# Two-layer transformer trunk with mixed attention and product-key expert retrieval

A Trainium2 kernel in Tile, and a series of changes to it. Each change is traced through the code, then its result is given.

For each of two layers `chain` runs a P stream of one 128-token block and an S stream of two through modulation, normalisation, four projections, attention, output projection and top-16 expert selection, and `experts` then runs over 128 expert chunks. The Python generators are interleaved by `run_tasks`, which always advances the task with the smallest accumulated cost, so those costs fix the order in which instructions are traced. TensorE writes PSUM banks from a few shared tags, ScalarE and VectorE evacuate them, SP and ACT issue the plain DMAs, and GpSimd gathers expert rows for P. Tile derives the waits for data from traced reads and writes, so a read is ordered only after writes traced before it, and a tile takes a slot of its tag at its first write.

## The inputs

The reference program's inputs, by name, type and shape:

~~~text
x_prompt: float32 [1, 128, 1024]
x_sample: float32 [1, 256, 1024]
cache_diff_k: float32 [1, 2, 128, 4, 2, 32]
cache_diff_v: float32 [1, 2, 128, 4, 64]
cache_gqa_k: float32 [1, 2, 128, 2, 64]
cache_gqa_v: float32 [1, 2, 128, 2, 64]
c: float32 [1, 1024]
c_ctx: float32 [1024]
ada_w: float32 [2, 1024, 6144]
ada_b: float32 [2, 6144]
norm1_g: float32 [2, 1024]
norm2_g: float32 [2, 1024]
w_in: float32 [2, 1024, 2048]
sgu_norm_g: float32 [2, 256]
sgu_w: float32 [2, 4, 128, 128]
sgu_b: float32 [2, 4, 128]
diff_lq1: float32 [2, 32]
diff_lk1: float32 [2, 32]
diff_lq2: float32 [2, 32]
diff_lk2: float32 [2, 32]
diff_subln_g: float32 [2, 64]
gqa_qnorm_g: float32 [2, 64]
gqa_knorm_g: float32 [2, 64]
w_out: float32 [2, 1024, 1024]
peer_wq: float32 [2, 1024, 1024]
peer_subkeys: float32 [2, 2, 128, 64]
peer_u: float32 [2, 16384, 1024]
peer_v: float32 [2, 16384, 1024]
final_g: float32 [1024]
~~~

## The kernel

This version passes the check below.

~~~python
import math
from contextlib import ExitStack
import concourse.bass as bass
import concourse.tile as tile
from concourse import mybir
from concourse.masks import make_identity
from concourse._compat import with_exitstack
F32 = mybir.dt.float32
BF16 = mybir.dt.bfloat16
F16 = mybir.dt.float16
F32R = mybir.dt.float32r
I32 = mybir.dt.int32
U32 = mybir.dt.uint32
AF = mybir.ActivationFunctionType
ALU = mybir.AluOpType
AX = mybir.AxisListType
D = 1024
KC = D // 128
DEPTH = 2
PAST = 128
NKEYS = 128
PH = 8
TOPK = 16
NSLOT = PH * TOPK
EPS = 1e-6
NEG = -3.0e38
DSCALE = 32 ** -0.5
GSCALE = 64 ** -0.5
GSC = 16384.0
NRAW, NHL, NG, NUG, NVG = 4, 6, 5, 2, 3
EARLY, SLOT_COST, ADA_COST, S_START = (36, 36), 4.0, 10.0, (40.0, 8.0)
CANDS = ((0, 1, 16, 0), (1, 1, 8, 16), (2, 2, 8, 24), (4, 4, 4, 40), (8, 8, 1, 56))
NROW = 256 + 64 + 64 + 64 + 4 * 32
HOOK = []
class Follow:
    def __init__(self, eng):
        self.eng, self.last = eng, None
    def __getattr__(self, name):
        f = getattr(self.eng, name)
        def g(*a, **k):
            self.last = f(*a, **k)
            for h in HOOK:
                h(self.last)
            return self.last
        return g
class Stream:
    def __init__(self, name, nb, row, blk0, past):
        self.name, self.nb, self.row, self.blk0, self.past = name, nb, row, blk0, past
        self.T = nb * 128
        self.NK = nb + (1 if past else 0)
        self.KT = self.NK * 128
@with_exitstack
def trunk_kernel(ctx, tc, xin, silu_c, wts, adab, ccol, crow, finalg, rope, ohc, io2, skt,
                 sgut, lkT, lv, ut, ug, vg, y, ck_d, cv_d, ck_g, cv_g):
    nc = tc.nc
    V, A, TE, SY, GP = nc.vector, nc.scalar, nc.tensor, nc.sync, nc.gpsimd
    cp = ctx.enter_context(tc.tile_pool(name="cp", bufs=1))
    pp = ctx.enter_context(tc.tile_pool(name="pp", bufs=1))
    sp = ctx.enter_context(tc.tile_pool(name="sp", bufs=2))
    gpool = ctx.enter_context(tc.tile_pool(name="gpool", bufs=1))
    sm = ctx.enter_context(tc.tile_pool(name="sm", bufs=4))
    dpool = ctx.enter_context(tc.tile_pool(name="dpool", bufs=2, space=bass.MemoryType.DRAM))
    V, TE, A, GP = Follow(V), Follow(TE), Follow(A), Follow(GP)
    cur = {}
    def bank(name):
        tag, n = cur["tags"][name]
        return cur["psum"].tile([128, 512], F32, tag=tag, name=name, bufs=n)
    def psum_phase(es, name, tags):
        cur["psum"] = es.enter_context(tc.tile_pool(name=name, bufs=1, space=bass.MemoryType.PSUM))
        cur["tags"] = {n: (t, k) for t, (k, names) in tags.items() for n in names}
    def evac(out, in_, scale=1.0):
        A.activation(out, in_, AF.Copy, scale=scale)
    ident = cp.tile([128, 128], F32, name="ident")
    make_identity(nc, ident)
    mhalf = cp.tile([128, 16], F32, name="mhalf")
    GP.memset(mhalf, -0.5)
    sT = cp.tile([128, KC, 32], F32, name="sT")
    SY.dma_start(sT, silu_c)
    A.activation(sT, sT, AF.Silu)
    rows16 = cp.tile([128, 2, 16, 16], F16, name="rows16")
    A.dma_start(rows16, ohc)
    c15 = cp.tile([128, NSLOT], U32, name="c15")
    GP.memset(c15, 15)
    ropet = cp.tile([128, 2, 96], F32, name="ropet")
    A.dma_start(ropet, rope)
    P = Stream("p", 1, 0, 0, False)
    S = Stream("s", 2, 1, 1, True)
    P.x = [xin[0]]
    S.x = [xin[1], xin[2]]
    def rstd_of(ss, n, width):
        r = sm.tile([128, 8], F32, name="rstd")
        r = r[:, 0:width]
        V.tensor_scalar(r, ss, 1.0 / n, EPS, op0=ALU.mult, op1=ALU.add)
        GP.tensor_tensor(r, r, mhalf[:, 0:width], op=ALU.pow)
        return r
    def transposes(cols):
        pt = bank("pt")
        for i, c in enumerate(cols):
            TE.transpose(pt[:, i * 128:(i + 1) * 128], c, ident)
        return pt
    class Layer:
        pass
    def new_layer(l):
        L = Layer()
        L.l = l
        L.lam_init = 0.8 - 0.6 * math.exp(-0.3 * l)
        L.modT = sp.tile([128, 4, KC, 2], F32, name="modT")
        L.cc = sp.tile([128, 20], F32, name="cc")
        A.dma_start(L.cc, ccol[l])
        L.grow = dpool.tile([2, 2, 128, 128], F32, name="grow")
        return L
    def ada_chunk(L, j, pieces):
        which, half = divmod(j, 2)
        ab = sm.tile([128, 128], F32, name="ab", bufs=2)
        A.dma_start(ab, adab[L.l, j])
        ps = bank("pada")
        k = 0
        for w in pieces:
            for kk in range(w.shape[1]):
                for q in range(4):
                    TE.matmul(ps[32 * q:32 * q + 32, 0:128], sT[:, k, :], w[:, kk, q * 128:(q + 1) * 128],
                              start=(k == 0), stop=(k == KC - 1), tile_position=(0, 32 * q))
                k += 1
        row = sm.tile([128, 128], F32, name="row", bufs=2)
        V.tensor_tensor(row, ps[:, 0:128], ab, op=ALU.add)
        if which in (2, 5):
            SY.dma_start(L.grow[which // 3, half], row)
            return
        pt = transposes([row])
        pv = pt[:, 0:128].rearrange("p (q r) -> p q r", r=32)[:, :, 0:2]
        m = {0: 0, 1: 1, 3: 2, 4: 3}[which]
        dst = L.modT[:, m, half * 4:(half + 1) * 4, :]
        if m % 2:
            g = L.cc[:, (m // 2) * 8 + half * 4:(m // 2) * 8 + half * 4 + 4]
            V.scalar_tensor_tensor(dst, pv, 1.0, g[:, :, None].to_broadcast([128, 4, 2]), op0=ALU.add, op1=ALU.mult)
        else:
            V.tensor_copy(dst, pv)
    def gate_half(L, which, half, row, gb):
        src = L.grow[which, half].rearrange("(q r) c -> q r c", r=32)[:, row, :]
        A.dma_start(gb.rearrange("p (q c) -> p q c", q=4), src[None].to_broadcast([128, 4, 128]))
    def gate_rows(L, which, row, gb):
        src = L.grow[which].rearrange("h (q r) c -> h q r c", r=32)[:, :, row, :]
        A.dma_start(gb.rearrange("p (h q c) -> p h q c", h=2, q=4), src[None].to_broadcast([128, 2, 4, 128]))
    class Retrieval:
        LAG = 4
        def __init__(self, l):
            self.l, self.n = l, 0
            self.dots, self.wgt = {}, {}
            self.acc = gpool.tile([128, D], F32, name="pacc")
        def gather(self, table, s, name, bufs):
            t = gpool.tile([128, D], F32, name=name, bufs=bufs)
            GP.indirect_dma_start(out=t, out_offset=None, in_=table[self.l],
                                  in_offset=bass.IndirectOffsetOnAxis(ap=P.ei[:, s:s + 1], axis=0))
            return t
        def slot_u(self, s):
            t = self.gather(ug, s, "ugt", NUG)
            if s % 4 == 0:
                self.d = sm.tile([128, 4], F32, name="dots")
            d = self.d
            V.scalar_tensor_tensor(t, t, 1.0, P.h2, op0=ALU.mult, op1=ALU.mult, accum_out=d[:, s % 4:s % 4 + 1])
            if s % 4 == 3:
                z = sm.tile([128, 4], F32, name="gz")
                V.tensor_tensor(z, d, d, op=ALU.mult)
                V.tensor_scalar(z, z, 0.044715, 1.0, op0=ALU.mult, op1=ALU.add)
                V.tensor_tensor(z, z, d, op=ALU.mult)
                A.activation(z, z, AF.Tanh, scale=math.sqrt(2.0 / math.pi))
                V.scalar_tensor_tensor(z, z, 1.0, d, op0=ALU.add, op1=ALU.mult)
                V.tensor_tensor(z, z, P.gate[:, s - 3:s + 1], op=ALU.mult)
                self.wgt[s // 4] = z
        def slot_v(self, s):
            t = self.gather(vg, s, "vgt", NVG)
            w = self.wgt[s // 4][:, s % 4:s % 4 + 1]
            if s == 0:
                V.tensor_scalar(self.acc, t, w, None, op0=ALU.mult)
            else:
                V.scalar_tensor_tensor(self.acc, t, w, self.acc, op0=ALU.mult, op1=ALU.add)
        def step(self):
            if self.n < NSLOT:
                self.slot_u(self.n)
            if self.LAG <= self.n < NSLOT + self.LAG:
                self.slot_v(self.n - self.LAG)
            self.n += 1
        def upto(self, n):
            while self.n < n:
                self.step()
    def chain(L, early_ada, Ln):
        l = L.l
        with ExitStack() as es:
            tp = es.enter_context(tc.tile_pool(name=f"tp{l}", bufs=1))
            psum_phase(es, f"pc{l}", {"sc": (3, ("sc", "pk")), "pt": (2, ("pt",)),
                                      "mm": (3, ("mm", "pm", "po", "pg", "pq", "pada"))})
            def s512(name="s512", w=512):
                t = tp.tile([128, 512], F32, tag="s512", name=name, bufs=8)
                return t[:, 0:w]
            def keysw(st, name):
                return tp.tile([128, st.KT], F32, tag="keys" + st.name, name=name, bufs=6 if st.past else 4)
            def wpiece(i, p, st, ll=l):
                t = tp.tile([128, 1024], F32, tag="w" + st.name, name="w", bufs=4 if st is P else 5)
                SY.dma_start(t, wts[ll, i, :, p * 1024:(p + 1) * 1024])
                return t
            def kpieces(i, st, ll=l):
                return [wpiece(i, p, st, ll).rearrange("p (k n) -> p k n", n=512) for p in range(4)]
            cr = tp.tile([128, NROW], F32, name="cr")
            A.dma_start(cr, crow[l].to_broadcast([128, NROW]))
            sgu = tp.tile([128, 4, 128], F32, name="sgu")
            A.dma_start(sgu, sgut[l])
            sk = tp.tile([128, 256], F32, name="sk")
            A.dma_start(sk, skt[l])
            lq = cr[:, 448:576].rearrange("p (a b d) -> p a b d", a=2, b=2)
            pr = sm.tile([128, 2, 32], F32, name="pr", bufs=1)
            V.tensor_tensor(pr, lq[:, :, 0, :], lq[:, :, 1, :], op=ALU.mult)
            sl_ = sm.tile([128, 2], F32, name="sl")
            V.tensor_reduce(sl_, pr, axis=AX.X, op=ALU.add)
            A.activation(sl_, sl_, AF.Exp)
            nlam = tp.tile([128, 1], F32, name="nlam")
            V.tensor_tensor(nlam, sl_[:, 1:2], sl_[:, 0:1], op=ALU.subtract)
            V.tensor_scalar(nlam, nlam, -L.lam_init, None, op0=ALU.add)
            subg = tp.tile([128, 64], F32, name="subg")
            V.tensor_scalar(subg, cr[:, 256:320], 1.0 - L.lam_init, None, op0=ALU.mult)
            def ada(M, js, cost):
                for j in js:
                    ada_chunk(M, j, kpieces(j, P, M.l))
                    yield cost
            def normed_T(st, n, hT, blocks):
                for b in blocks:
                    xn = st.xs[b]
                    ss = sm.tile([128, 1], F32, name="ss")
                    A.activation(s512("junk").bitcast(BF16), xn, AF.Square, accum_out=ss)
                    r = rstd_of(ss, D, 1)
                    V.tensor_scalar(xn, xn, r, None, op0=ALU.mult)
                    for g in range(2):
                        pt = transposes([xn[:, k * 128:(k + 1) * 128] for k in range(4 * g, 4 * g + 4)])
                        for q in range(4):
                            k = g * 4 + q
                            o = hT[:, k, b * 128:(b + 1) * 128]
                            i = pt[:, q * 128:(q + 1) * 128]
                            sca = L.modT[:, 2 * n + 1, k, st.row:st.row + 1]
                            shi = L.modT[:, 2 * n, k, st.row:st.row + 1]
                            if q % 2:
                                A.activation(o, i, AF.Identity, bias=shi, scale=sca)
                            else:
                                V.tensor_scalar(o, i, sca, shi, op0=ALU.mult, op1=ALU.add)
                    yield 4
            def mm_tok(st, hT, i, blocks=None):
                ws = kpieces(i, st)
                blocks = range(st.nb) if blocks is None else blocks
                pss = [bank("mm") for _ in blocks]
                for p in range(4):
                    for ps, b in zip(pss, blocks):
                        for kk in range(2):
                            k = 2 * p + kk
                            TE.matmul(ps, hT[:, k, b * 128:(b + 1) * 128], ws[p][:, kk, :],
                                      start=(k == 0), stop=(k == KC - 1))
                return pss
            def rope_to(out, x, nh, half, blk):
                o = out.rearrange("p (h x d) -> p h x d", x=2, d=half)
                i = x.rearrange("p (h x d) -> p h x d", x=2, d=half)
                c0 = 0 if half == 16 else 32
                cos = ropet[:, blk, c0:c0 + half][:, None, :].to_broadcast([128, nh, half])
                sin = ropet[:, blk, c0 + half:c0 + 2 * half][:, None, :].to_broadcast([128, nh, half])
                t = s512("ropt", nh * 2 * half)
                tv = t.rearrange("p (h x d) -> p h x d", x=2, d=half)
                V.tensor_tensor(tv[:, :, 0, :], i[:, :, 1, :], sin, op=ALU.mult)
                V.tensor_tensor(tv[:, :, 1, :], i[:, :, 0, :], sin, op=ALU.mult)
                V.tensor_tensor(o[:, :, 0, :], i[:, :, 0, :], cos, op=ALU.mult)
                V.tensor_tensor(o[:, :, 1, :], i[:, :, 1, :], cos, op=ALU.mult)
                V.tensor_tensor(o[:, :, 0, :], o[:, :, 0, :], tv[:, :, 0, :], op=ALU.subtract)
                V.tensor_tensor(o[:, :, 1, :], o[:, :, 1, :], tv[:, :, 1, :], op=ALU.add)
            def head_rstd(src, n):
                sq = s512("sq", n * 64)
                A.activation(sq, src, AF.Square)
                ss = sm.tile([128, 8], F32, name="ssq")
                V.tensor_reduce(ss[:, 0:n], sq.rearrange("p (h d) -> p h d", d=64), axis=AX.X, op=ALU.add)
                return rstd_of(ss[:, 0:n], 64, n)
            def qknorm(ps, n, gain, out):
                r = head_rstd(ps, n)
                ov = out.rearrange("p (h d) -> p h d", d=64)
                pv = ps.rearrange("p (h d) -> p h d", d=64)
                V.tensor_tensor(ov, pv, r[:, :, None].to_broadcast([128, n, 64]), op=ALU.mult)
                V.tensor_tensor(ov, ov, gain[:, None, :].to_broadcast([128, n, 64]), op=ALU.mult)
            def alloc_mix(st):
                n = st.name
                st.dqT = tp.tile([128, 2, st.T], F32, name=f"dqT{n}")
                st.dkT = tp.tile([128, 2, st.KT], F32, name=f"dkT{n}")
                st.gqT = tp.tile([128, 4, st.T], F32, name=f"gqT{n}")
                st.gkT = tp.tile([128, st.KT], F32, name=f"gkT{n}")
                st.v = tp.tile([128, st.NK, 384], F32, name=f"v{n}")
                st.mixT = tp.tile([128, KC, st.T], F32, name=f"mixT{n}")
                if st.past:
                    A.dma_start(st.dkT[:, :, st.T:], lkT[l, :, 0:2, :])
                    A.dma_start(st.gkT[:, st.T:], lkT[l, :, 2, :])
                    A.dma_start(st.v[:, st.nb, :], lv[l])
            def proj0(st, hT):
                pss = mm_tok(st, hT, 12)
                yield 7 * st.nb
                for b, ps in enumerate(pss):
                    ga = s512("ga")
                    A.activation(ga, ps, AF.Gelu_apprx_tanh)
                    sq = s512("sq", 256)
                    ss = sm.tile([128, 1], F32, name="ss")
                    A.activation(sq, ga[:, 256:512], AF.Square, accum_out=ss)
                    r = rstd_of(ss, 256, 1)
                    av = s512("av", 256)
                    V.scalar_tensor_tensor(av, ga[:, 256:512], r, cr[:, 0:256], op0=ALU.mult, op1=ALU.mult)
                    pm = bank("pm")
                    for g in range(4):
                        c0 = min(64 * g, 128)
                        TE.matmul(pm[:, g * 128:(g + 1) * 128], sgu[:, g, :], av[:, c0:c0 + 128], start=True, stop=True)
                    am = s512("am", 256)
                    for g in range(4):
                        c0 = 64 * g - min(64 * g, 128)
                        V.scalar_tensor_tensor(am[:, g * 64:(g + 1) * 64], pm[:, g * 128 + c0:g * 128 + c0 + 64],
                                               L.cc[:, 16 + g:17 + g], ga[:, g * 64:(g + 1) * 64],
                                               op0=ALU.add, op1=ALU.mult)
                    pt = transposes([am[:, 0:128], am[:, 128:256]])
                    evac(st.mixT[:, 0:2, b * 128:(b + 1) * 128], pt[:, 0:256].rearrange("p (a t) -> p a t", a=2))
                    yield 2
            def proj1(st, hT):
                pss = mm_tok(st, hT, 13)
                yield 7 * st.nb
                for b, ps in enumerate(pss):
                    dqk = s512("dqk")
                    if st.past:
                        rope_to(dqk, ps, 16, 16, b)
                    else:
                        A.activation(dqk, ps, AF.Copy)
                        SY.dma_start(ck_d[l], dqk[:, 256:512])
                    pt = transposes([dqk[:, i * 128:(i + 1) * 128] for i in range(4)])
                    sl = slice(b * 128, (b + 1) * 128)
                    A.activation(st.dqT[:, :, sl], pt[:, 0:256].rearrange("p (a t) -> p a t", a=2), AF.Copy, scale=DSCALE)
                    V.tensor_copy(st.dkT[:, :, sl], pt[:, 256:512].rearrange("p (a t) -> p a t", a=2))
                    yield 2
            def proj2(st, hT):
                pss = mm_tok(st, hT, 14)
                yield 7 * st.nb
                for b, ps in enumerate(pss):
                    A.activation(st.v[:, b, :], ps[:, 0:384], AF.Copy)
                    gk = s512("gk", 128)
                    qknorm(ps[:, 384:512], 2, cr[:, 384:448], gk)
                    if st.past:
                        gr = s512("gkr", 128)
                        rope_to(gr, gk, 2, 32, b)
                        gk = gr
                    else:
                        SY.dma_start(cv_d[l], st.v[:, 0, 0:256])
                        SY.dma_start(cv_g[l], st.v[:, 0, 256:384])
                        SY.dma_start(ck_g[l], gk)
                    pt = transposes([gk])
                    evac(st.gkT[:, b * 128:(b + 1) * 128], pt[:, 0:128])
                    yield 2
            def proj3(st, hT):
                pss = mm_tok(st, hT, 15)
                yield 7 * st.nb
                for b, ps in enumerate(pss):
                    gq = s512("gq")
                    qknorm(ps, 8, cr[:, 320:384], gq)
                    if st.past:
                        gr = s512("gqr")
                        rope_to(gr, gq, 8, 32, b)
                        gq = gr
                    pt = transposes([gq[:, i * 128:(i + 1) * 128] for i in range(4)])
                    evac(st.gqT[:, :, b * 128:(b + 1) * 128], pt.rearrange("p (a t) -> p a t", a=4), scale=GSCALE)
                    yield 2
            def softmax_exp(st, ps, e, sums):
                nm = sm.tile([128, 1], F32, name="nm")
                V.tensor_reduce(nm, ps[:, 0:st.KT], axis=AX.X, op=ALU.max, negate=True)
                A.activation(e, ps[:, 0:st.KT], AF.Exp, bias=nm, accum_out=sums)
            def wT_of(st, w):
                pt = transposes([w[:, k * 128:(k + 1) * 128] for k in range(st.NK)])
                wT = keysw(st, "wT")
                evac(wT[:, 0:st.KT], pt[:, 0:st.KT])
                return wT
            def diff_head(st, b, h, po):
                sl = slice(b * 128, (b + 1) * 128)
                es_ = []
                sums = sm.tile([128, 2], F32, name="sums")
                for x in range(2):
                    f = (2 * h + x) * 32
                    a, off = f // 128, f % 128
                    ps = bank("sc")
                    TE.matmul(ps[:, 0:st.KT], st.dqT[off:off + 32, a, sl], st.dkT[off:off + 32, a, :],
                              start=True, stop=True, tile_position=(off, 0))
                    e = keysw(st, "e")
                    softmax_exp(st, ps, e[:, 0:st.KT], sums[:, x:x + 1])
                    es_.append(e[:, 0:st.KT])
                    yield 0.6
                V.reciprocal(sums, sums)
                V.tensor_tensor(sums[:, 1:2], sums[:, 1:2], nlam, op=ALU.mult)
                V.tensor_scalar(es_[1], es_[1], sums[:, 1:2], None, op0=ALU.mult)
                V.scalar_tensor_tensor(es_[0], es_[0], sums[:, 0:1], es_[1], op0=ALU.mult, op1=ALU.add)
                yield 0.6
                wT = wT_of(st, es_[0])
                yield 0.6
                c0 = 128 * (h // 2)
                for k in range(st.NK):
                    TE.matmul(po[:, h * 128:(h + 1) * 128], wT[:, k * 128:(k + 1) * 128], st.v[:, k, c0:c0 + 128],
                              start=(k == 0), stop=(k == st.NK - 1))
                yield 0.6
            def diff_out(st, b, po):
                sl = slice(b * 128, (b + 1) * 128)
                pv = po.rearrange("p (a x y d) -> p a x y d", a=2, x=2, y=2)
                ob = s512("ob", 256)
                obv = ob.rearrange("p (h d) -> p h d", h=4)
                for h in range(4):
                    A.activation(obv[:, h, :], pv[:, h // 2, h % 2, h % 2, :], AF.Copy)
                r = head_rstd(ob, 4)
                for h in range(4):
                    V.scalar_tensor_tensor(obv[:, h, :], obv[:, h, :], r[:, h:h + 1], subg, op0=ALU.mult, op1=ALU.mult)
                pt = transposes([ob[:, 0:128], ob[:, 128:256]])
                evac(st.mixT[:, 2:4, sl], pt[:, 0:256].rearrange("p (a t) -> p a t", a=2))
            def gqa_head(st, b, h, po):
                sl = slice(b * 128, (b + 1) * 128)
                kv, a = divmod(h, 4)
                ps = bank("sc")
                TE.matmul(ps[:, 0:st.KT], st.gqT[kv * 64:kv * 64 + 64, a, sl], st.gkT[kv * 64:kv * 64 + 64, :],
                          start=True, stop=True, tile_position=(kv * 64, 0))
                e = keysw(st, "e")
                sums = sm.tile([128, 2], F32, name="sums")
                softmax_exp(st, ps, e, sums[:, 0:1])
                yield 0.6
                V.reciprocal(sums[:, 0:1], sums[:, 0:1])
                V.tensor_scalar(e, e, sums[:, 0:1], None, op0=ALU.mult)
                yield 0.6
                wT = wT_of(st, e)
                yield 0.6
                x, hp = h % 2, h // 2
                for k in range(st.NK):
                    TE.matmul(po[x * 64:x * 64 + 64, hp * 128:(hp + 1) * 128], st.v[:, k, 256 + kv * 64:256 + kv * 64 + 64],
                              wT[:, k * 128:(k + 1) * 128], start=(k == 0), stop=(k == st.NK - 1),
                              tile_position=(0, x * 64))
                yield 0.6
            def attention(st, b):
                sl = slice(b * 128, (b + 1) * 128)
                po = bank("po")
                yield from merge([diff_head(st, b, h, po) for h in range(4)], 3)
                diff_out(st, b, po)
                pg = bank("pg")
                yield from merge([gqa_head(st, b, h, pg) for h in range(8)], 3)
                evac(st.mixT[:, 4:8, sl], pg.rearrange("p (a t) -> p a t", a=4))
            def merge(gens, width):
                gens, live = list(gens), []
                while gens or live:
                    while gens and len(live) < width:
                        live.append(gens.pop(0))
                    for g in list(live):
                        cost = next(g, None)
                        if cost is None:
                            live.remove(g)
                        else:
                            yield cost
            tasks = []
            def spawn(g, at):
                tasks.append([at, len(tasks), g])
            def run_tasks():
                live = tasks
                while live:
                    t = min(live, key=lambda t: (t[0], t[1]))
                    cur["now"] = t[0]
                    cost = next(t[2], None)
                    if cost is None:
                        live.remove(t)
                    else:
                        t[0] += cost
            def load_x(st, b):
                t = tp.tile([128, D], F32, tag="x" + st.name, name="x", bufs=2 if st is P else 3)
                SY.dma_start(t, st.x[b])
                st.xs[b] = t
            def wout(st, b):
                load_x(st, b)
                x = st.xs[b]
                for half in range(2):
                    hs = slice(half * 512, (half + 1) * 512)
                    ps, = mm_tok(st, st.mixT, 16 + half, [b])
                    t = s512("wo")
                    gate_half(L, 0, half, st.row, t)
                    yield 7
                    V.tensor_tensor(t, ps, t, op=ALU.mult)
                    V.tensor_tensor(x[:, hs], x[:, hs], t, op=ALU.add)
                xd = dpool.tile([128, D], F32, name=f"x1{st.name}{b}")
                SY.dma_start(xd, x)
                st.x[b] = xd
            def peer_q(st, b, h2T, qT):
                sl = slice(b * 128, (b + 1) * 128)
                for h in range(PH):
                    yield 1.8
                    w = wpiece(18 + h // 4, h % 4, st).rearrange("p (k n) -> p k n", n=128)
                    ps = bank("pq")
                    for k in range(KC):
                        TE.matmul(ps[:, 0:128], w[:, k, :], h2T[:, k, sl], start=(k == 0), stop=(k == KC - 1))
                    evac(qT[:, h, :], ps[:, 0:128])
            def top16(src, sv, si, tmp):
                V.max(sv[:, 0:8], src)
                V.max_index(si[:, 0:8], sv[:, 0:8], src)
                V.match_replace(tmp, sv[:, 0:8], src, NEG)
                V.max(sv[:, 8:16], tmp)
                V.max_index(si[:, 8:16], sv[:, 8:16], tmp)
            def peer_topk(st, b, qT, gscale):
                alt = "01"[st.past and b == 0]
                sv = tp.tile([128, PH, 2, 16], F32, name="sv", tag="sv" + alt)
                si = tp.tile([128, PH, 2, 16], U32, name="si", tag="si" + alt)
                ts_ = tp.tile([128, PH, 16], F32, name="ts", tag="ts" + alt)
                ti = tp.tile([128, PH, 16], U32, name="ti", tag="ti" + alt)
                for h in range(PH):
                    yield 2
                    ps = bank("pk")
                    TE.matmul(ps[:, 0:256], qT[:, h, :], sk, start=True, stop=True)
                    for x in range(2):
                        top16(ps[:, x * 128:(x + 1) * 128], sv[:, h, x, :], si[:, h, x, :], s512("tmp", 128))
                yield 2
                cand = s512("cand").rearrange("p (h c) -> p h c", h=PH)
                for a0, na, nb, off in CANDS:
                    V.tensor_tensor(cand[:, :, off:off + na * nb].rearrange("p h (a b) -> p h a b", a=na),
                                    sv[:, :, 0, a0:a0 + na, None].to_broadcast([128, PH, na, nb]),
                                    sv[:, :, 1, None, 0:nb].to_broadcast([128, PH, na, nb]), op=ALU.add)
                for h in range(PH):
                    yield 0.7
                    top16(cand[:, h], ts_[:, h, :], ti[:, h, :], s512("tmp", 64))
                yield 2
                gate = tp.tile([128, PH, 16], F32, name="gate", tag="gate" + alt) if st.past else pp.tile([128, PH, 16], F32, name="gateP")
                V.tensor_tensor(gate, ts_, ts_[:, :, 0:1].to_broadcast([128, PH, 16]), op=ALU.subtract)
                A.activation(gate, gate, AF.Exp)
                gs = sm.tile([128, PH], F32, name="gs")
                V.tensor_reduce(gs, gate, axis=AX.X, op=ALU.add)
                V.reciprocal(gs, gs)
                V.tensor_scalar(gs, gs, gscale, None, op0=ALU.mult)
                V.tensor_tensor(gate, gate, gs[:, :, None].to_broadcast([128, PH, 16]), op=ALU.mult)
                pos = ti.rearrange("p h j -> p (h j)")
                pf = s512("pf", 128)
                V.tensor_copy(pf, pos)
                sh = s512("sh", 128)
                V.tensor_scalar(sh, pf, 56.0, 2.0, op0=ALU.is_ge, op1=ALU.mult)
                V.scalar_tensor_tensor(sh, pf, 40.0, sh, op0=ALU.is_ge, op1=ALU.add)
                shi = s512("shi", 128).bitcast(U32)
                V.scalar_tensor_tensor(shi, pf, 16.0, sh, op0=ALU.is_ge, op1=ALU.add)
                V.tensor_tensor(shi, c15, shi, op=ALU.logical_shift_right)
                V.tensor_tensor(shi, pos, shi, op=ALU.bitwise_and)
                key = s512("key", 128).bitcast(F16).rearrange("p (x n) -> p x n", x=2)
                V.tensor_copy(key[:, 0], pf)
                V.tensor_copy(key[:, 1], shi)
                val = s512("val", 128).bitcast(F16).rearrange("p (h x a) -> p h x a", h=PH, x=2)
                V.tensor_copy(val, si)
                V.tensor_tensor(val[:, :, 0, 1:16], si[:, :, 0, 1:16], si[:, :, 0, 0:15], op=ALU.subtract)
                eo = tp.tile([128, 2, NSLOT], F32, name="eo", tag="eo" + alt)
                for x in range(2):
                    for h0 in (0, 4):
                        hs = slice(h0, h0 + 4)
                        eq = s512("eq").bitcast(F16).rearrange("p (a n) -> p a n", a=16)
                        eqv = eq.rearrange("p a (h j) -> p a h j", h=4)
                        V.tensor_tensor(eqv, key[:, x, None, h0 * 16:h0 * 16 + 64].rearrange("p o (h j) -> p o h j", h=4)
                                        .to_broadcast([128, 16, 4, 16]),
                                        rows16[:, x, :, None, :].to_broadcast([128, 16, 4, 16]),
                                        op=ALU.is_equal if x else ALU.is_ge)
                        V.tensor_tensor(eqv, eqv, val[:, hs, x].rearrange("p h a -> p a h")[:, :, :, None]
                                        .to_broadcast([128, 16, 4, 16]), op=ALU.mult)
                        for w in (8, 4, 2):
                            V.tensor_tensor(eq[:, 0:w], eq[:, 0:w], eq[:, w:2 * w], op=ALU.add)
                        V.tensor_tensor(eo[:, x, h0 * 16:h0 * 16 + 64], eq[:, 0], eq[:, 1], op=ALU.add)
                yield 8
                return gate.rearrange("p a b -> p (a b)"), eo
            R = None
            R = Retrieval(l)
            def stream(st, ada_js):
                st.xs = {}
                for b in range(st.nb):
                    load_x(st, b)
                yield from ada(L, ada_js[0], 4)
                alloc_mix(st)
                hT = tp.tile([128, KC, st.T], F32, name=f"hT{st.name}")
                yield from normed_T(st, 0, hT, range(st.nb))
                for pj in (proj0, proj1, proj2, proj3):
                    yield from pj(st, hT)
                yield from ada(L, ada_js[1], 4)
                st.h2T = tp.tile([128, KC, st.T], F32, name=f"hT{st.name}")
                if st.past:
                    st.hh = pp.tile([128, KC, st.T], F32R, name="hh")
                    st.hl = pp.tile([128, KC, st.T], F32R, name="hl")
                    st.i12 = pp.tile([128, 2, st.T], F16, name="i12")
                    st.gg = pp.tile([128, 2, st.T], F16, name="gg")
                yield from block(st, 0, ada_js)
            def block(st, b, ada_js):
                sl = slice(b * 128, (b + 1) * 128)
                yield from attention(st, b)
                if b + 1 < st.nb:
                    spawn(block(st, b + 1, ada_js), cur["now"])
                yield from wout(st, b)
                yield from ada(L, ada_js[2], 4)
                yield from normed_T(st, 1, st.h2T, [b])
                qT = tp.tile([128, PH, 128], F32, name="qT", bufs=2)
                yield from peer_q(st, b, st.h2T, qT)
                yield from ada(L, ada_js[3], 4)
                if not st.past:
                    st.h2 = pp.tile([128, D], F32, name="h2")
                    for g in range(2):
                        pt = transposes([st.h2T[:, g * 4 + q, :] for q in range(4)])
                        evac(st.h2[:, g * 512:(g + 1) * 512], pt)
                    st.gate, eo = yield from peer_topk(st, 0, qT, 0.5)
                    ef = tp.tile([128, NSLOT], F32, name="ef")
                    V.scalar_tensor_tensor(ef, eo[:, 0], float(NKEYS), eo[:, 1], op0=ALU.mult, op1=ALU.add)
                    st.ei = pp.tile([128, NSLOT], I32, name="ei")
                    V.tensor_copy(st.ei, ef)
                    spawn(early(), cur["now"])
                    if Ln is not None:
                        spawn(ada(Ln, range(12), ADA_COST), cur["now"])
                    return
                A.activation(st.hh[:, :, sl], st.h2T[:, :, sl], AF.Copy)
                V.tensor_tensor(st.hl[:, :, sl], st.h2T[:, :, sl], st.hh.bitcast(F32)[:, :, sl], op=ALU.subtract)
                gate, eo = yield from peer_topk(st, b, qT, GSC)
                pt = transposes([eo[:, 0], eo[:, 1], gate])
                V.tensor_copy(st.i12[:, :, sl], pt[:, 0:256].rearrange("p (a t) -> p a t", a=2))
                V.tensor_copy(st.gg[:, 0, sl], pt[:, 256:384])
                V.tensor_tensor(st.gg[:, 1, sl], pt[:, 256:384], st.gg[:, 0, sl], op=ALU.subtract)
            def early():
                while R.n < EARLY[l]:
                    R.step()
                    yield SLOT_COST
            first = ((0, 1, 2, 3), (4, 5), (6, 7, 8, 9), (10, 11)) if early_ada else ((), (), (), ())
            spawn(stream(P, first), 0.0)
            spawn(stream(S, ((), (), (), ())), S_START[l])
            run_tasks()
            return R
    def experts(L, R):
        l = L.l
        last = l == DEPTH - 1
        with ExitStack() as es:
            bp = es.enter_context(tc.tile_pool(name=f"bp{l}", bufs=1))
            psum_phase(es, f"pb{l}", {"acc": (4, ("acc",)), "pP": (2, ("pP",)), "pG": (2, ("pG", "pada", "pt"))})
            ohio = bp.tile([128, 128, 16], F16, name="ohio")
            SY.dma_start(ohio, io2)
            def raw(src):
                t = bp.tile([128, 1024], F32, tag="raw", name="raw", bufs=NRAW)
                SY.dma_start(t, src)
                return t
            def split(src):
                hi = bp.tile([128, 1024], F32R, tag="hl", name="hi", bufs=NHL)
                A.activation(hi, src, AF.Copy)
                lo = bp.tile([128, 1024], F32R, tag="hl", name="lo", bufs=NHL)
                V.tensor_tensor(lo, src, hi.bitcast(F32), op=ALU.subtract)
                return hi, lo
            G = {}
            def g_chunk(half, t0):
                if t0 == 0:
                    for e in range(4):
                        G[half * 4 + e] = bp.tile([128, 16, S.T], F32, tag="G", name="G", bufs=NG)
                ts_ = slice(t0, t0 + 16)
                o2 = bp.tile([128, 128, 16], F16, name="o2", bufs=1)
                V.tensor_tensor(o2, ohio, S.i12[:, 1, None, ts_].to_broadcast([128, 128, 16]), op=ALU.is_equal)
                o1 = bp.tile([128, 64, 16], F16, name="o1", bufs=1)
                V.tensor_tensor(o1, ohio[:, half * 64:half * 64 + 64, :],
                                S.i12[:, 0, None, ts_].to_broadcast([128, 64, 16]), op=ALU.is_equal)
                rr = []
                for x in range(2):
                    r = bp.tile([128, 64, 16], F16, tag="r1", name="r1", bufs=3)
                    V.tensor_tensor(r, o1, S.gg[:, x, None, ts_].to_broadcast([128, 64, 16]), op=ALU.mult)
                    rr.append(r)
                for g in range(2):
                    ps = bank("pG")
                    pv = ps.rearrange("p (t i) -> p t i", t=8)
                    for t in range(8):
                        for x in range(2):
                            TE.matmul(pv[:, t, :], o2[:, :, g * 8 + t], rr[x][:, :, g * 8 + t], start=(x == 0), stop=(x == 1))
                    for e in range(4):
                        A.activation(G[half * 4 + e][:, :, t0 + g * 8:t0 + g * 8 + 8],
                                     pv[:, :, e * 16:(e + 1) * 16].rearrange("p t i -> p i t"), AF.Copy, scale=1.0 / GSC)
            acc = [bank("acc") for _ in range(4)]
            def upass(c, uh, ul):
                ps = bank("pP")
                n = 0
                for k in range(KC):
                    for a, b in ((uh, S.hh), (ul, S.hh), (uh, S.hl)):
                        TE.matmul(ps[:, 0:S.T], a[:, k * 128:(k + 1) * 128], b[:, k, :], start=(n == 0), stop=(n == 3 * KC - 1))
                        n += 1
                act = bp.tile([128, S.T], F32, name="act", bufs=2)
                A.activation(act, ps[:, 0:S.T], AF.Gelu_apprx_tanh)
                W = bp.tile([128, S.T], F32, name="W", bufs=2)
                V.tensor_tensor(W, act, G[c // 16][:, c % 16, :], op=ALU.mult)
                wh = bp.tile([128, S.T], F32R, name="wh", bufs=2)
                A.activation(wh, W, AF.Copy)
                wl = bp.tile([128, S.T], F32R, name="wl", bufs=2)
                V.tensor_tensor(wl, W, wh.bitcast(F32), op=ALU.subtract)
                return wh, wl
            def vpass(c, wh, wl, vh, vl):
                for tb in range(2):
                    for n, (a, b) in enumerate(((wh, vh), (wh, vl), (wl, vh))):
                        for half in range(2):
                            TE.matmul(acc[tb * 2 + half], a[:, tb * 128:(tb + 1) * 128], b[:, half * 512:(half + 1) * 512],
                                      start=(c == 0 and n == 0), stop=(c == NKEYS - 1 and n == 2))
            for t0 in range(0, S.T, 16):
                g_chunk(0, t0)
            prev = None
            for c in range(NKEYS + 1):
                if c < NKEYS:
                    u = split(raw(ut[l, c]))
                    v = split(raw(vg[l][c * 128:(c + 1) * 128, :]))
                    w = upass(c, *u)
                    if prev is not None:
                        vpass(*prev)
                    prev = (c, *w, *v)
                    if 48 <= c < 64:
                        g_chunk(1, (c - 48) * 16)
                    if not 48 <= c < 64:
                        k = c if c < 48 else c - 16
                        with tc.issue_after(V.last.ins):
                            R.upto(EARLY[l] + -(-(NSLOT + R.LAG - EARLY[l]) * (k + 1) // (NKEYS - 16)))
                if c == NKEYS:
                    vpass(*prev)
            def update(st, b, parts):
                gb = bp.tile([128, D], F32, tag="raw", name="gb", bufs=NRAW)
                gate_rows(L, 1, st.row, gb)
                x = bp.tile([128, D], F32, tag="raw", name="xr", bufs=NRAW)
                SY.dma_start(x, st.x[b])
                for src, hs in parts:
                    V.tensor_tensor(gb[:, hs], src, gb[:, hs], op=ALU.mult)
                V.tensor_tensor(x, x, gb, op=ALU.add)
                if not last:
                    xd = dpool.tile([128, D], F32, name=f"x2{st.name}{b}")
                    SY.dma_start(xd, x)
                    st.x[b] = xd
                    return
                fg = bp.tile([128, D], F32, tag="raw", name="fg", bufs=NRAW)
                A.dma_start(fg, finalg.to_broadcast([128, D]))
                ss = sm.tile([128, 1], F32, name="ss")
                A.activation(gb, x, AF.Square, accum_out=ss)
                r = rstd_of(ss, D, 1)
                V.scalar_tensor_tensor(gb, x, r, fg, op0=ALU.mult, op1=ALU.mult)
                SY.dma_start(y[st.blk0 + b], gb)
            h0, h1 = slice(0, 512), slice(512, 1024)
            for b in range(2):
                update(S, b, ((acc[2 * b], h0), (acc[2 * b + 1], h1)))
            update(P, 0, ((R.acc, slice(0, D)),))
    L = new_layer(0)
    for l in range(DEPTH):
        Ln = new_layer(l + 1) if l + 1 < DEPTH else None
        R = chain(L, l == 0, Ln)
        experts(L, R)
        L = Ln
def _layout(inputs):
    import numpy as np
    f = {k: np.asarray(v) for k, v in inputs.items()}
    f32 = np.float32
    a = {}
    a["xin"] = np.concatenate([f["x_prompt"].reshape(1, 128, D), f["x_sample"].reshape(2, 128, D)], 0)
    cs = np.stack([f["c_ctx"], f["c"][0]], -1)
    a["silu_c"] = np.concatenate([cs, np.zeros((D, 30), f32)], -1).reshape(KC, 128, 32).transpose(1, 0, 2)
    def chunks(w):
        n = w.shape[-1] // 512
        return w.reshape(DEPTH, KC, 128, n, 512).transpose(0, 3, 2, 1, 4).reshape(DEPTH, n, 128, KC * 512)
    w_in = f["w_in"]
    gq = w_in[:, :, 1280:1792].reshape(DEPTH, D, 8, 64)[:, :, [0, 4, 1, 5, 2, 6, 3, 7], :].reshape(DEPTH, D, 512)
    w_in = np.concatenate([w_in[:, :, 0:1280], w_in[:, :, 1920:2048], w_in[:, :, 1792:1920], gq], -1)
    wq = f["peer_wq"].reshape(DEPTH, KC, 128, 2, 4, 128).transpose(0, 3, 2, 4, 1, 5).reshape(DEPTH, 2, 128, KC * 512)
    a["wts"] = np.concatenate([chunks(f["ada_w"]), chunks(w_in), chunks(f["w_out"]), wq], 1)
    adab = np.zeros((DEPTH, 12, 4, 32, 128), f32)
    adab[:, :, :, 0:2, :] = f["ada_b"].reshape(DEPTH, 12, 4, 1, 128)
    a["adab"] = adab.reshape(DEPTH, 12, 128, 128)
    col = lambda w: w.reshape(DEPTH, -1, 128).transpose(0, 2, 1)
    a["ccol"] = np.concatenate([col(f["norm1_g"]), col(f["norm2_g"]), f["sgu_b"].transpose(0, 2, 1)], -1)
    a["crow"] = np.concatenate([f[k] for k in ("sgu_norm_g", "diff_subln_g", "gqa_qnorm_g", "gqa_knorm_g",
                                               "diff_lq1", "diff_lk1", "diff_lq2", "diff_lk2")],
                               -1).reshape(DEPTH, 1, NROW)
    a["finalg"] = f["final_g"].reshape(1, D)
    tabs = []
    for dim in (32, 64):
        row = np.repeat(np.arange(4, dtype=f32), 64)
        colp = np.tile(np.arange(64, dtype=f32), 4)
        q = dim // 4
        inv = (f32(10000.0) ** (-np.arange(q, dtype=f32) / f32(q))).astype(f32)
        ang = np.concatenate([row[:, None] * inv, colp[:, None] * inv], -1).astype(f32)
        tabs += [np.cos(ang).astype(f32), np.sin(ang).astype(f32)]
    a["rope"] = np.concatenate(tabs, -1).reshape(2, 128, 96).transpose(1, 0, 2)
    start = np.array([off + i * nb for _, na, nb, off in CANDS for i in range(na)])
    a["ohc"] = np.broadcast_to(np.stack([start, np.arange(16)])[None, :, :, None], (128, 2, 16, 16)).astype(np.float16)
    a["io2"] = np.broadcast_to(np.arange(128, dtype=np.float16)[None, :, None], (128, 128, 16))
    skt = np.zeros((DEPTH, 128, 256), f32)
    sk = f["peer_subkeys"]
    skt[:, 0:64, 0:128] = sk[:, 0].transpose(0, 2, 1)
    skt[:, 64:128, 128:256] = sk[:, 1].transpose(0, 2, 1)
    a["skt"] = skt
    a["sgut"] = f["sgu_w"].transpose(0, 3, 1, 2)
    dk = f["cache_diff_k"][0].reshape(DEPTH, 128, 2, 128).transpose(0, 3, 2, 1)
    gk = f["cache_gqa_k"][0].reshape(DEPTH, 128, 1, 128).transpose(0, 3, 2, 1)
    a["lkT"] = np.concatenate([dk, gk], 2)
    a["lv"] = np.concatenate([f["cache_diff_v"][0].reshape(DEPTH, 128, 256),
                              f["cache_gqa_v"][0].reshape(DEPTH, 128, 128)], -1)
    u = f["peer_u"]
    a["ut"] = u.reshape(DEPTH, NKEYS, 128, KC, 128).transpose(0, 1, 4, 3, 2).reshape(DEPTH, NKEYS, 128, D)
    for l in range(DEPTH):
        a[f"ug{l}"] = u[l]
        a[f"vg{l}"] = f["peer_v"][l]
    return {k: np.ascontiguousarray(v) for k, v in a.items()}
_OUTS = [("y", (3, 128, D)), ("ck_d", (DEPTH, 128, 256)), ("cv_d", (DEPTH, 128, 256)),
         ("ck_g", (DEPTH, 128, 128)), ("cv_g", (DEPTH, 128, 128))]
def kernel(**inputs):
    import concourse.bacc as _bacc
    from concourse.bass_utils import run_bass_kernel_spmd as _run
    nc = _bacc.Bacc("TRN2", target_bir_lowering=False, num_devices=1)
    arrays, args = {}, {}
    for name, arr in _layout(inputs).items():
        arrays[f"in_{name}"] = arr
        t = nc.dram_tensor(f"in_{name}", arr.shape, mybir.dt.from_np(arr.dtype), kind="ExternalInput").ap()
        args[name] = t
    for n in ("ug", "vg"):
        args[n] = [args.pop(f"{n}{l}") for l in range(DEPTH)]
    for name, shape in _OUTS:
        args[name] = nc.dram_tensor(f"out_{name}", shape, F32, kind="ExternalOutput").ap()
    with tile.TileContext(nc) as tc:
        trunk_kernel(tc, **args)
    r = _run(nc, [arrays], core_ids=[0]).results[0]
    y = r["out_y"]
    return (y[0:1].reshape(1, 128, D), y[1:3].reshape(1, 256, D),
            r["out_ck_d"].reshape(1, DEPTH, 128, 4, 2, 32), r["out_cv_d"].reshape(1, DEPTH, 128, 4, 64),
            r["out_ck_g"].reshape(1, DEPTH, 128, 2, 64), r["out_cv_g"].reshape(1, DEPTH, 128, 2, 64))
~~~

## The check

Each version is built for the chip and then run in the instruction-level simulator with its race detector on. The run must end, and the outputs must be finite and agree with the reference within bounds. A version can fail by a data race (a PSUM bank conflict among them), a semaphore race, a deadlock, NaN or inf, wrong values, a read of memory that it has not written, or a refusal by the build. The simulator fills memory that was never written with NaN and refuses most reads of bytes that still belong to an earlier tile. Tile gives a tile its slot at its first write; tiles of one tag take their slots in the order in which the code first writes them, while other ready work may be reordered; a deadlock over slots is found when the kernel is built.

## Change 1, to the kernel above

~~~diff
--- before.py
+++ after.py
@@ -157,7 +157,8 @@
             if s % 4 == 0:
                 self.d = sm.tile([128, 4], F32, name="dots")
             d = self.d
-            V.scalar_tensor_tensor(t, t, 1.0, P.h2, op0=ALU.mult, op1=ALU.mult, accum_out=d[:, s % 4:s % 4 + 1])
+            junk = gpool.tile([128, D], BF16, name="junk")
+            V.scalar_tensor_tensor(junk, t, 1.0, P.h2, op0=ALU.mult, op1=ALU.mult, accum_out=d[:, s % 4:s % 4 + 1])
             if s % 4 == 3:
                 z = sm.tile([128, 4], F32, name="gz")
                 V.tensor_tensor(z, d, d, op=ALU.mult)
@@ -190,10 +191,10 @@
             psum_phase(es, f"pc{l}", {"sc": (3, ("sc", "pk")), "pt": (2, ("pt",)),
                                       "mm": (3, ("mm", "pm", "po", "pg", "pq", "pada"))})
             def s512(name="s512", w=512):
-                t = tp.tile([128, 512], F32, tag="s512", name=name, bufs=8)
+                t = tp.tile([128, 512], F32, tag="s512", name=name, bufs=9)
                 return t[:, 0:w]
-            def keysw(st, name):
-                return tp.tile([128, st.KT], F32, tag="keys" + st.name, name=name, bufs=6 if st.past else 4)
+            def s384(name):
+                return tp.tile([128, 384], F32, tag="s384", name=name, bufs=6)
             def wpiece(i, p, st, ll=l):
                 t = tp.tile([128, 1024], F32, tag="w" + st.name, name="w", bufs=4 if st is P else 5)
                 SY.dma_start(t, wts[ll, i, :, p * 1024:(p + 1) * 1024])
@@ -367,7 +368,7 @@
                 A.activation(e, ps[:, 0:st.KT], AF.Exp, bias=nm, accum_out=sums)
             def wT_of(st, w):
                 pt = transposes([w[:, k * 128:(k + 1) * 128] for k in range(st.NK)])
-                wT = keysw(st, "wT")
+                wT = s384("wT")
                 evac(wT[:, 0:st.KT], pt[:, 0:st.KT])
                 return wT
             def diff_head(st, b, h, po):
@@ -380,7 +381,7 @@
                     ps = bank("sc")
                     TE.matmul(ps[:, 0:st.KT], st.dqT[off:off + 32, a, sl], st.dkT[off:off + 32, a, :],
                               start=True, stop=True, tile_position=(off, 0))
-                    e = keysw(st, "e")
+                    e = s384("e")
                     softmax_exp(st, ps, e[:, 0:st.KT], sums[:, x:x + 1])
                     es_.append(e[:, 0:st.KT])
                     yield 0.6
@@ -414,7 +415,7 @@
                 ps = bank("sc")
                 TE.matmul(ps[:, 0:st.KT], st.gqT[kv * 64:kv * 64 + 64, a, sl], st.gkT[kv * 64:kv * 64 + 64, :],
                           start=True, stop=True, tile_position=(kv * 64, 0))
-                e = keysw(st, "e")
+                e = s384("e")[:, 0:st.KT]
                 sums = sm.tile([128, 2], F32, name="sums")
                 softmax_exp(st, ps, e, sums[:, 0:1])
                 yield 0.6
@@ -495,11 +496,10 @@
                 V.max(sv[:, 8:16], tmp)
                 V.max_index(si[:, 8:16], sv[:, 8:16], tmp)
             def peer_topk(st, b, qT, gscale):
-                alt = "01"[st.past and b == 0]
-                sv = tp.tile([128, PH, 2, 16], F32, name="sv", tag="sv" + alt)
-                si = tp.tile([128, PH, 2, 16], U32, name="si", tag="si" + alt)
-                ts_ = tp.tile([128, PH, 16], F32, name="ts", tag="ts" + alt)
-                ti = tp.tile([128, PH, 16], U32, name="ti", tag="ti" + alt)
+                sv = tp.tile([128, PH, 2, 16], F32, name="sv")
+                si = tp.tile([128, PH, 2, 16], U32, name="si")
+                ts_ = tp.tile([128, PH, 16], F32, name="ts")
+                ti = tp.tile([128, PH, 16], U32, name="ti")
                 for h in range(PH):
                     yield 2
                     ps = bank("pk")
@@ -516,7 +516,7 @@
                     yield 0.7
                     top16(cand[:, h], ts_[:, h, :], ti[:, h, :], s512("tmp", 64))
                 yield 2
-                gate = tp.tile([128, PH, 16], F32, name="gate", tag="gate" + alt) if st.past else pp.tile([128, PH, 16], F32, name="gateP")
+                gate = tp.tile([128, PH, 16], F32, name="gate") if st.past else pp.tile([128, PH, 16], F32, name="gateP")
                 V.tensor_tensor(gate, ts_, ts_[:, :, 0:1].to_broadcast([128, PH, 16]), op=ALU.subtract)
                 A.activation(gate, gate, AF.Exp)
                 gs = sm.tile([128, PH], F32, name="gs")
@@ -540,22 +540,20 @@
                 val = s512("val", 128).bitcast(F16).rearrange("p (h x a) -> p h x a", h=PH, x=2)
                 V.tensor_copy(val, si)
                 V.tensor_tensor(val[:, :, 0, 1:16], si[:, :, 0, 1:16], si[:, :, 0, 0:15], op=ALU.subtract)
-                eo = tp.tile([128, 2, NSLOT], F32, name="eo", tag="eo" + alt)
+                eo = tp.tile([128, 2, NSLOT], F32, name="eo")
                 for x in range(2):
-                    for h0 in (0, 4):
-                        hs = slice(h0, h0 + 4)
-                        eq = s512("eq").bitcast(F16).rearrange("p (a n) -> p a n", a=16)
-                        eqv = eq.rearrange("p a (h j) -> p a h j", h=4)
-                        V.tensor_tensor(eqv, key[:, x, None, h0 * 16:h0 * 16 + 64].rearrange("p o (h j) -> p o h j", h=4)
-                                        .to_broadcast([128, 16, 4, 16]),
-                                        rows16[:, x, :, None, :].to_broadcast([128, 16, 4, 16]),
-                                        op=ALU.is_equal if x else ALU.is_ge)
-                        V.tensor_tensor(eqv, eqv, val[:, hs, x].rearrange("p h a -> p a h")[:, :, :, None]
-                                        .to_broadcast([128, 16, 4, 16]), op=ALU.mult)
-                        for w in (8, 4, 2):
-                            V.tensor_tensor(eq[:, 0:w], eq[:, 0:w], eq[:, w:2 * w], op=ALU.add)
-                        V.tensor_tensor(eo[:, x, h0 * 16:h0 * 16 + 64], eq[:, 0], eq[:, 1], op=ALU.add)
-                yield 8
+                    yield 2
+                    eq = tp.tile([128, 16, NSLOT], F16, name="eq")
+                    eqv = eq.rearrange("p a (h j) -> p a h j", h=PH)
+                    V.tensor_tensor(eqv, key[:, x, None, :].rearrange("p o (h j) -> p o h j", h=PH).to_broadcast([128, 16, PH, 16]),
+                                    rows16[:, x, :, None, :].to_broadcast([128, 16, PH, 16]),
+                                    op=ALU.is_equal if x else ALU.is_ge)
+                    V.tensor_tensor(eqv, eqv, val[:, :, x].rearrange("p h a -> p a h")[:, :, :, None].to_broadcast([128, 16, PH, 16]),
+                                    op=ALU.mult)
+                    yield 2
+                    for w in (8, 4, 2):
+                        V.tensor_tensor(eq[:, 0:w], eq[:, 0:w], eq[:, w:2 * w], op=ALU.add)
+                    V.tensor_tensor(eo[:, x], eq[:, 0], eq[:, 1], op=ALU.add)
                 return gate.rearrange("p a b -> p (a b)"), eo
             R = None
             R = Retrieval(l)
~~~

The change sends the `slot_u` product to a BF16 `junk` tile, puts both streams' attention tiles in one six-slot `s384` tag, and makes `peer_topk` use single-slot tags and a full-width `eq`. Two things are to be checked: whether interleaved heads can always obtain an `s384` slot without a circular wait, and whether interleaved `peer_topk` calls release `sv`, `si`, `eq` and `eo` without one.

A `diff_head` holds two `s384` tiles until its combine; `wT` is first written after the transposes that last read `es_[0]`. A `gqa_head` holds one. `merge` runs three heads, so one attention needs at most 6 of 6 slots. Attention lasts 52 yields of 0.6, or 31.2. In layer 0, P has it from 64 to 95.2, S block 0 from 120 and block 1 from 151.2; in layer 1, P from 40 to 71.2 and S from 88. None overlap.

In layer 0, P's `peer_topk` ends at 185.2, where `ef` reads `eo`; S block 0 first writes `sv` at 185.6. Block 1 writes `sv` and `si` at 216.8, after block 0's last `si` read at 209.2, and its `eq` comes at 242.4, after block 0 ends at 217.2. In layer 1, P ends at 137.2 and S starts at 153.6; block 1 starts at 184.8, after block 0's last `si` read at 177.2, and its `eq` comes at 210.4, after block 0 ends at 185.2. Code order thus satisfies every single-slot tag, so these tags close no circle. `key` and `val` now keep two of the nine `s512` slots across the new yields, beside at most one `wo` tile, and the steps traced between take at most two more.

`tp` shrinks by 512 B and `junk` adds 2048 B: 207.4 KiB in all, against about 208 in the Trainium skill's SBUF page.

Verdict: it passes the check.

Result: the version passed the check.

## Change 2, to the kernel above

~~~diff
--- before.py
+++ after.py
@@ -28,7 +28,7 @@
 GSCALE = 64 ** -0.5
 GSC = 16384.0
 NRAW, NHL, NG, NUG, NVG = 4, 6, 5, 2, 3
-EARLY, SLOT_COST, ADA_COST, S_START = (36, 36), 4.0, 10.0, (40.0, 8.0)
+EARLY, SLOT_COST, ADA_COST, P_START, S_START, P_RATE = (12, 12), 4.0, 10.0, (0.0, 0.0), (8.0, 8.0), 1.0
 CANDS = ((0, 1, 16, 0), (1, 1, 8, 16), (2, 2, 8, 24), (4, 4, 4, 40), (8, 8, 1, 56))
 NROW = 256 + 64 + 64 + 64 + 4 * 32
 HOOK = []
@@ -559,35 +559,31 @@
                 return gate.rearrange("p a b -> p (a b)"), eo
             R = None
             R = Retrieval(l)
-            def stream(st, ada_js):
+            def stream(st):
                 st.xs = {}
                 for b in range(st.nb):
                     load_x(st, b)
-                yield from ada(L, ada_js[0], 4)
                 alloc_mix(st)
                 hT = tp.tile([128, KC, st.T], F32, name=f"hT{st.name}")
                 yield from normed_T(st, 0, hT, range(st.nb))
                 for pj in (proj0, proj1, proj2, proj3):
                     yield from pj(st, hT)
-                yield from ada(L, ada_js[1], 4)
                 st.h2T = tp.tile([128, KC, st.T], F32, name=f"hT{st.name}")
                 if st.past:
                     st.hh = pp.tile([128, KC, st.T], F32R, name="hh")
                     st.hl = pp.tile([128, KC, st.T], F32R, name="hl")
                     st.i12 = pp.tile([128, 2, st.T], F16, name="i12")
                     st.gg = pp.tile([128, 2, st.T], F16, name="gg")
-                yield from block(st, 0, ada_js)
-            def block(st, b, ada_js):
+                yield from block(st, 0)
+            def block(st, b):
                 sl = slice(b * 128, (b + 1) * 128)
                 yield from attention(st, b)
                 if b + 1 < st.nb:
-                    spawn(block(st, b + 1, ada_js), cur["now"])
+                    spawn(block(st, b + 1), cur["now"])
                 yield from wout(st, b)
-                yield from ada(L, ada_js[2], 4)
                 yield from normed_T(st, 1, st.h2T, [b])
                 qT = tp.tile([128, PH, 128], F32, name="qT", bufs=2)
                 yield from peer_q(st, b, st.h2T, qT)
-                yield from ada(L, ada_js[3], 4)
                 if not st.past:
                     st.h2 = pp.tile([128, D], F32, name="h2")
                     for g in range(2):
@@ -609,13 +605,17 @@
                 V.tensor_copy(st.i12[:, :, sl], pt[:, 0:256].rearrange("p (a t) -> p a t", a=2))
                 V.tensor_copy(st.gg[:, 0, sl], pt[:, 256:384])
                 V.tensor_tensor(st.gg[:, 1, sl], pt[:, 256:384], st.gg[:, 0, sl], op=ALU.subtract)
+            def slower(g, rate):
+                for cost in g:
+                    yield cost / rate
             def early():
                 while R.n < EARLY[l]:
                     R.step()
                     yield SLOT_COST
-            first = ((0, 1, 2, 3), (4, 5), (6, 7, 8, 9), (10, 11)) if early_ada else ((), (), (), ())
-            spawn(stream(P, first), 0.0)
-            spawn(stream(S, ((), (), (), ())), S_START[l])
+            if early_ada:
+                spawn(ada(L, range(12), 5), -20.0)
+            spawn(slower(stream(P), P_RATE), P_START[l])
+            spawn(stream(S), S_START[l])
             run_tasks()
             return R
     def experts(L, R):
~~~

The change moves layer 0's `ada` chunks out of the P stream into a task spawned at -20.0, starts S at 8.0 in both layers, and lowers `EARLY` to (12, 12). Two things are to be checked: whether each `modT` and `grow` part is written before the first `normed_T` or `gate_half` that reads it, and whether the three-bank `mm` tag serves the overlapping tasks without a circular wait.

The new task costs 5 per chunk, so chunk j is traced at -20 + 5j. Chunks 0 to 3 fill `modT` m = 0 and 1 from -20 to -5; P's first `normed_T` is at 0 and S's at 8. Chunks 4 and 5 write `grow` at 0 and 5; the first `gate_half` is P's at 71.2. Chunks 6 to 9 fill m = 2 and 3 by 25; the second `normed_T` is P's at 85.2. Every read is traced behind its write, so Tile makes it wait.

Across yields P's projection holds one `mm` bank and S's holds two. Chunks 8, 9 and 11, at 20, 25 and 35, find all three held, P's by `proj1`, `proj2` and `proj3`. Their `pada` waits until one is released, and P's can be. The readers of that bank are the copies into `dqk` and `st.v` and the `qknorm` work, which need `st.v`'s own slot and `s512`, `ssq` and `rstd` slots, and no `pada`, `ab`, `row`, `w` or `pt` tile of the chunk. They can run first, the bank is released, and no circle closes. The other chunks find at most two banks held; after 35, P's `po`, `pg` or `wout` bank beside S's two makes three.

Verdict: it passes the check.

Result: the version passed the check.

## Change 3, on top of change 1

~~~diff
--- before.py
+++ after.py
@@ -193,8 +193,8 @@
             def s512(name="s512", w=512):
                 t = tp.tile([128, 512], F32, tag="s512", name=name, bufs=9)
                 return t[:, 0:w]
-            def s384(name):
-                return tp.tile([128, 384], F32, tag="s384", name=name, bufs=6)
+            def keysw(st, name):
+                return tp.tile([128, st.KT], F32, tag="keys" + st.name, name=name, bufs=6)
             def wpiece(i, p, st, ll=l):
                 t = tp.tile([128, 1024], F32, tag="w" + st.name, name="w", bufs=4 if st is P else 5)
                 SY.dma_start(t, wts[ll, i, :, p * 1024:(p + 1) * 1024])
@@ -368,7 +368,7 @@
                 A.activation(e, ps[:, 0:st.KT], AF.Exp, bias=nm, accum_out=sums)
             def wT_of(st, w):
                 pt = transposes([w[:, k * 128:(k + 1) * 128] for k in range(st.NK)])
-                wT = s384("wT")
+                wT = keysw(st, "wT")
                 evac(wT[:, 0:st.KT], pt[:, 0:st.KT])
                 return wT
             def diff_head(st, b, h, po):
@@ -381,7 +381,7 @@
                     ps = bank("sc")
                     TE.matmul(ps[:, 0:st.KT], st.dqT[off:off + 32, a, sl], st.dkT[off:off + 32, a, :],
                               start=True, stop=True, tile_position=(off, 0))
-                    e = s384("e")
+                    e = keysw(st, "e")
                     softmax_exp(st, ps, e[:, 0:st.KT], sums[:, x:x + 1])
                     es_.append(e[:, 0:st.KT])
                     yield 0.6
@@ -415,7 +415,7 @@
                 ps = bank("sc")
                 TE.matmul(ps[:, 0:st.KT], st.gqT[kv * 64:kv * 64 + 64, a, sl], st.gkT[kv * 64:kv * 64 + 64, :],
                           start=True, stop=True, tile_position=(kv * 64, 0))
-                e = s384("e")[:, 0:st.KT]
+                e = keysw(st, "e")
                 sums = sm.tile([128, 2], F32, name="sums")
                 softmax_exp(st, ps, e, sums[:, 0:1])
                 yield 0.6
@@ -496,10 +496,11 @@
                 V.max(sv[:, 8:16], tmp)
                 V.max_index(si[:, 8:16], sv[:, 8:16], tmp)
             def peer_topk(st, b, qT, gscale):
-                sv = tp.tile([128, PH, 2, 16], F32, name="sv")
-                si = tp.tile([128, PH, 2, 16], U32, name="si")
-                ts_ = tp.tile([128, PH, 16], F32, name="ts")
-                ti = tp.tile([128, PH, 16], U32, name="ti")
+                alt = "01"[st.past and b == 0]
+                sv = tp.tile([128, PH, 2, 16], F32, name="sv", tag="sv" + alt)
+                si = tp.tile([128, PH, 2, 16], U32, name="si", tag="si" + alt)
+                ts_ = tp.tile([128, PH, 16], F32, name="ts", tag="ts" + alt)
+                ti = tp.tile([128, PH, 16], U32, name="ti", tag="ti" + alt)
                 for h in range(PH):
                     yield 2
                     ps = bank("pk")
@@ -516,7 +517,7 @@
                     yield 0.7
                     top16(cand[:, h], ts_[:, h, :], ti[:, h, :], s512("tmp", 64))
                 yield 2
-                gate = tp.tile([128, PH, 16], F32, name="gate") if st.past else pp.tile([128, PH, 16], F32, name="gateP")
+                gate = tp.tile([128, PH, 16], F32, name="gate", tag="gate" + alt) if st.past else pp.tile([128, PH, 16], F32, name="gateP")
                 V.tensor_tensor(gate, ts_, ts_[:, :, 0:1].to_broadcast([128, PH, 16]), op=ALU.subtract)
                 A.activation(gate, gate, AF.Exp)
                 gs = sm.tile([128, PH], F32, name="gs")
@@ -540,9 +541,8 @@
                 val = s512("val", 128).bitcast(F16).rearrange("p (h x a) -> p h x a", h=PH, x=2)
                 V.tensor_copy(val, si)
                 V.tensor_tensor(val[:, :, 0, 1:16], si[:, :, 0, 1:16], si[:, :, 0, 0:15], op=ALU.subtract)
-                eo = tp.tile([128, 2, NSLOT], F32, name="eo")
+                eo = tp.tile([128, 2, NSLOT], F32, name="eo", tag="eo" + alt)
                 for x in range(2):
-                    yield 2
                     eq = tp.tile([128, 16, NSLOT], F16, name="eq")
                     eqv = eq.rearrange("p a (h j) -> p a h j", h=PH)
                     V.tensor_tensor(eqv, key[:, x, None, :].rearrange("p o (h j) -> p o h j", h=PH).to_broadcast([128, 16, PH, 16]),
@@ -550,10 +550,10 @@
                                     op=ALU.is_equal if x else ALU.is_ge)
                     V.tensor_tensor(eqv, eqv, val[:, :, x].rearrange("p h a -> p a h")[:, :, :, None].to_broadcast([128, 16, PH, 16]),
                                     op=ALU.mult)
-                    yield 2
                     for w in (8, 4, 2):
                         V.tensor_tensor(eq[:, 0:w], eq[:, 0:w], eq[:, w:2 * w], op=ALU.add)
                     V.tensor_tensor(eo[:, x], eq[:, 0], eq[:, 1], op=ALU.add)
+                yield 8
                 return gate.rearrange("p a b -> p (a b)"), eo
             R = None
             R = Retrieval(l)
~~~

The change replaces `s384` with per-stream `keysw` tags of six slots each, restores the `alt` tags in `peer_topk`, and moves its yields after the `eq` loop, keeping nine `s512` slots and the full-width `eq`. Two things are to be checked: whether P and S block 1 can share the "0" tags without a circular wait, and whether `tp` fits in SBUF beside the outer pools.

`alt` is "0" for P and for S block 1, and "1" for S block 0. In layer 0, P's `peer_topk` ends at cost 185.2, where `ef` makes the last read of `eo`; S block 1 first writes `sv` at 216.8. In layer 1 the two costs are 137.2 and 184.8. P is traced past its last access before block 1 takes a "0" slot, so sharing those tags closes no circle.

Per partition `tp` now holds `s512` 9 x 2048 = 18432 B, the key tags 6 x 512 + 6 x 1536 = 12288, the `w` tags 9 x 4096 = 36864, the layer constants 5664 with `nlam` padded to 32, the `alloc_mix` tiles 33792, `hT` 12288, `x` 20480, `qT` 8192, the doubled top-k tags 9216, `eq` 4096 and `ef` 512. That is 161824 B.

The outer pools are open at the same time: `cp` 3904, `pp` 23552, `sp` 704, `gpool` with `junk` 26624 and `sm` 3456, or 58240 B. Together they need 220064 B, while the Trainium skill's SBUF page leaves about 208 KiB, 212992 B. Opening layer 0's `tp` overruns by some 7 KB, so the kernel cannot be built.

Verdict: the build refuses it.

Result: the version was refused by the build.

~~~text
ValueError: Not enough space for pool "tp0" with 158.03125 kb per partition, max_allocated=0 in MemoryType.SB. There was 150.96875 kb per partition left
  Pool allocated at kernel.py:190
  line 804, in kernel: trunk_kernel(tc, **args)
~~~
